# A change to a kernel

A Trainium2 kernel in Tile. Each change is traced through the code before it is run; then its result is given, and at the end why.

## The inputs

From the reference program:

~~~python
D_MODEL = 1024
BATCH = 1
SEQ = 128
DEPTH = 2
DEC_BATCH = 1
DEC_SEQ = 512
PAST_LEN = 256
GRID_W = 64
Q_BLOCK = 128
EPS = 1e-6
ROPE_BASE = 10000.0
MLA_HEADS = 8
MLA_Q_RANK = 256
MLA_KV_RANK = 128
MLA_NOPE = 64
MLA_ROPE = 32
MLA_V = 64
MLA_QK = MLA_NOPE + MLA_ROPE
RET_HEADS = 4
RET_DK = 64
RET_DV = 128
RET_CHUNK = 64
DIFF_HEADS = 4
DIFF_DH = 64
DIFF_W = DIFF_HEADS * 2 * DIFF_DH
RWKV_HEADS = 8
RWKV_HS = 64
RWKV_W = RWKV_HEADS * RWKV_HS
RWKV_W_LORA = 64
RWKV_A_LORA = 64
RWKV_G_LORA = 128
D_FF = 2816
EVEN_SIZES = (MLA_Q_RANK, MLA_KV_RANK, MLA_ROPE, RET_HEADS * RET_DK, RET_HEADS * RET_DK, RET_HEADS * RET_DV, RET_HEADS * RET_DV)
EVEN_IN = sum(EVEN_SIZES)
RWKV_SIZES = (RWKV_W, RWKV_W, RWKV_W, RWKV_W_LORA, RWKV_W_LORA, RWKV_A_LORA, RWKV_A_LORA, RWKV_G_LORA)
RWKV_IN = sum(RWKV_SIZES)
ODD_SIZES = (DIFF_W, DIFF_W, DIFF_W, RWKV_IN)
ODD_IN = sum(ODD_SIZES)
kernel_name = 'hybrid_diffusion_prefix_trunk_step'
~~~

The reference program's inputs, by name, type and shape:

~~~text
x_prompt: float32 [1, 128, 1024]
x_sample: float32 [1, 512, 1024]
cache_mla_ckv: float32 [1, 1, 256, 128]
cache_mla_krope: float32 [1, 1, 256, 32]
state_ret: float32 [1, 1, 2, 4, 64, 128]
cache_diff_k: float32 [1, 1, 256, 4, 2, 64]
cache_diff_v: float32 [1, 1, 256, 4, 128]
state_rwkv: float32 [1, 1, 2, 8, 64, 64]
c: float32 [1, 1024]
c_ctx: float32 [1024]
ada_w: float32 [2, 1024, 6144]
ada_b: float32 [2, 6144]
norm_mix_g: float32 [2, 1024]
norm_ffn_g: float32 [2, 1024]
w_out: float32 [2, 1024, 1024]
ffn_up: float32 [2, 1024, 5632]
ffn_conv_w: float32 [2, 3, 5632]
ffn_conv_b: float32 [2, 5632]
ffn_down: float32 [2, 2816, 1024]
a_w_in: float32 [1, 1024, 1952]
mla_q_norm: float32 [1, 256]
mla_kv_norm: float32 [1, 128]
mla_w_uq: float32 [1, 256, 768]
mla_w_ukv: float32 [1, 128, 1024]
mla_qn: float32 [1, 96]
mla_kn: float32 [1, 96]
ret_decay: float32 [1, 2, 4]
ret_gn: float32 [1, 512]
b_w_in: float32 [1, 1024, 3456]
diff_qn: float32 [1, 64]
diff_kn: float32 [1, 64]
diff_lam: float32 [1, 4, 64]
diff_gn: float32 [1, 512]
rwkv_mu: float32 [1, 1920]
rwkv_w0: float32 [1, 2, 512]
rwkv_w_up: float32 [1, 2, 64, 512]
rwkv_a0: float32 [1, 2, 512]
rwkv_a_up: float32 [1, 2, 64, 512]
rwkv_g_up: float32 [1, 128, 512]
rwkv_k_k: float32 [1, 512]
rwkv_k_a: float32 [1, 512]
rwkv_r_k: float32 [1, 8, 64]
rwkv_gn: float32 [1, 512]
~~~

## The kernel

This version passes the check below. Parts that the changes do not touch are left out, as marked.

~~~python
import math
from contextlib import ExitStack, contextmanager
import numpy as np
import concourse.bass as bass
import concourse.tile as tile
from concourse import mybir
F32 = mybir.dt.float32
F32R = mybir.dt.float32r
I32 = mybir.dt.int32
AF = mybir.ActivationFunctionType
OP = mybir.AluOpType
AX = mybir.AxisListType
PSUM = bass.MemoryType.PSUM
D = 1024
LAT, CTX, TOK, PAST = 512, 128, 640, 256
FF = 2816
NFT = FF // 128
EPS = 1e-6
# ... lines 19 to 25 stand in the diff
    ("cw0", 132), ("cw1", 132), ("cb0", 44), ("cb1", 44), ("qnorm", 2), ("kvnorm", 1),
    ("qn", 1), ("kn", 1), ("qn1", 1), ("kn1", 1), ("retgn", 4), ("diffgn", 4),
    ("mu", 15), ("kk", 4), ("ka", 4), ("rk", 4), ("rgn", 4), ("a0", 8),
]
_ROW = [("qnr", 32), ("knr", 32), ("dqn", 64), ("dkn", 64), ("decay", 8), ("lam", 256)]
_CST = [("cosm", 128), ("sinm", 128), ("reta", 128), ("retb", 128),
        ("qpf", 128), ("qpb", 128), ("kpf", 1), ("kpb", 1)]
_CST2 = [("tri0", 130), ("tri1", 130), ("mask", 128), ("blk2", 2)]
_CST3 = [("st64", 32), ("st128", 32), ("sel", 512)]
def _offs(spec):
    d, o = {}, 0
    for n, w in spec:
        d[n] = (o, w)
        o += w
    return d, o
VOFF, VLEN = _offs(_VEC)
# ... lines 42 to 45 left out
def _rope_tables(rot):
    n = rot // 4
    t = np.arange(LAT)
# ... lines 49 to 85 left out
def _consts3():
    out = np.zeros((128, C3LEN), np.float32)
    st = out[:, C3OFF["st64"][0]:]
    st[:64, 0] = 1.0
    st[64:, 1] = 1.0
    st[:, 32:34] = 1.0 / 128
# ... lines 92 to 96 left out
def _fm(v):
    return np.asarray(v).reshape(-1, 128).T
def _layout(x):
# ... lines 100 to 102 left out
    o["xT"] = np.ascontiguousarray(xs.T.reshape(8, 128, TOK))
# ... lines 104 to 137 left out
    o["ident"] = np.eye(128, dtype=np.float32)
# ... lines 139 to 146 left out
    cq, ckv, kr, rq, rk, rv, rg = np.split(wa, np.cumsum([256, 128, 32, 256, 256, 512]), axis=1)
    o["wa_fm"] = fm_w(np.concatenate([cq, ckv, rq, rk, rg], 1))
    o["wa_tm"] = tm_w(np.concatenate([rv, kr], 1), 272)
    o["w_uq"] = a["mla_w_uq"][0].reshape(2, 128, 768)
    o["w_ukv"] = np.ascontiguousarray(a["mla_w_ukv"][0].reshape(128, 8, 2, 64).transpose(0, 2, 1, 3)).reshape(128, 1024)
    o["ckvT"] = np.ascontiguousarray(a["cache_mla_ckv"][0, 0].T)
# ... lines 153 to 166 left out
    for l in range(2):
        o[f"w_out{l}"] = fm_w(a["w_out"][l])
        o[f"up{l}"] = fm_w(a["ffn_up"][l])
# ... lines 170 to 173 left out
NSTEP = {"dense": 64, "mla_proj": 35, "mla_attn": 61, "retention": 30, "ada_side": 18, "pre": 36, "lb": 32, "lc": 5, "steps": 13}
# ... lines 175 to 178 left out
class Side:
    def __init__(self, gen, tc):
        self.gen, self.tc, self.acc, self.marks = gen, tc, 0.0, [None] * (LAG + 1)
# ... lines 182 to 186 left out
    def step(self):
# ... lines 188 to 190 left out
        if m is not None:
# ... lines 192 to 195 left out
def weave(bg, rate, *parts):
    ev = []
    for i, (g, b, e) in enumerate(parts):
# ... lines 199 to 202 left out
    for _, i in ev:
        n0 = len(bg.traced()) if bg is not None else 0
        next(parts[i][0], None)
        if bg is not None:
            bg.mark(n0)
            bg.acc += rate / len(ev)
            while bg.acc >= 1:
                bg.acc -= 1
                bg.step()
    for g, _, _ in parts:
        for _ in g:
            pass
class Trunk:
    def __init__(self, tc, a, stack):
        self.tc, self.nc, self.a = tc, tc.nc, a
        self.st = stack
        ent = stack.enter_context
        self.cp = ent(tc.tile_pool(name="consts", bufs=1))
        self.sp = ent(tc.tile_pool(name="sp", bufs=6))
        self.dp = ent(tc.tile_pool(name="dram", bufs=2, space=bass.MemoryType.DRAM))
        self.n = 0
        self.jobs, self.cur, self.dma_at, self.split_at = [], 0, 0, 0
        self.raw, self.ready = {}, {}
        self.RA, self.SA = 4, 1
        self.limit = 1 << 30
    def pool(self, name, bufs=1, side="right"):
        return self.tc.tile_pool(name=self.nm(name), bufs=bufs, side=side, reuse_waits="tile")
    def psum(self, name, bufs=1):
# ... lines 231 to 238 stand in the diff
        with self.psum("psp", ps) as self.psp, self.psum("mmp", mm) as self.mmp:
            yield
    def X(self, s):
        return self.xp.tile([128, TOK], F32, name=self.nm(s), tag="x")
    def xload(self, src, eng=None):
        self.x = []
        for k in range(8):
            t = self.xp.tile([128, TOK], F32, name=self.nm("x"), tag="x")
            (eng or self.nc.scalar).dma_start(t, src[k])
            self.x.append(t)
    def spill(self, tiles, tag):
        ds = []
        for i, t in enumerate(tiles):
            d = self.dp.tile([128, TOK], F32, name=self.nm("sp"), tag=f"{tag}{i}")
# ... lines 253 to 255 left out
    @contextmanager
    def tpool(self, n, w=TOK):
        prev = getattr(self, "tp", None)
        with self.pool("tp", n) as p:
            self.tp, pw, self.tw = p, getattr(self, "tw", 0), w
            yield p
        self.tp, self.tw = prev, pw
    def A(self, s="a", dt=F32R, w=TOK):
        t = self.actp.tile([128, TOK], dt, name=self.nm(s), tag="act")
        return t[:, :w]
    def nm(self, s):
        self.n += 1
        return f"{s}{self.n}"
    def T(self, s="t", w=TOK, dt=F32):
        t = self.tp.tile([128, self.tw], dt, name=self.nm(s), tag="t")
        return t[:, :w]
    def W(self, s="w", w=1024, dt=F32):
        t = self.wp.tile([128, 1024], dt, name=self.nm(s), tag="w")
        return t[:, :w]
    def S(self, s, w, tag=None):
        return self.sp.tile([128, w], F32, name=self.nm(s), tag=tag or f"s{w}", bufs=12 if w == 1 else 3)
    def MM(self):
        return self.mmp.tile([128, 1024], F32, name=self.nm("mm"), tag="mm")
    def PS(self, s="ps"):
        return self.psp.tile([128, 512], F32, name=self.nm(s), tag="ps")
    def vec(self, n, j=0, w=1):
        o, _ = VOFF[n]
# ... lines 283 to 289 left out
    def setup(self):
# ... lines 291 to 294 left out
        self.ident = self.cp.tile([128, 128], F32, name="ident")
        nc.scalar.dma_start(self.ident, a["ident"])
# ... lines 297 to 299 left out
        for i, v in enumerate((1.0 / D, 1.0 / 256, 1.0 / 128, 1.0 / 64)):
            nc.gpsimd.memset(self.invd[:, i:i + 1], v)
        self.ada = [self.cp.tile([128, 48, 2], F32, name=f"ada{l}") for l in range(2)]
        self.nx = None
# ... lines 304 to 307 left out
        nc.scalar.activation(th, cT, AF.Tanh, scale=0.5)
# ... lines 309 to 311 left out
    def setup_late(self):
        nc, a = self.nc, self.a
        self.rt = self.cp.tile([128, RLEN], F32, name="rt")
        for t, src in ((self.rt, bass.AP(tensor=a["row"].tensor, offset=a["row"].offset, ap=[[0, 128], [1, RLEN]])), (self.ct, a["cst"])):
            i = nc.sync.dma_start(t, src)
# ... lines 317 to 319 left out
        sel = self.W("sel", 512)
        nc.sync.dma_start(sel, a["cst3"][:, 64:])
        nc.gpsimd.tensor_copy(self.sel.rearrange("p a f -> p (a f)"), sel)
    def job(self, kind, ap, shape):
        self.jobs.append((kind, ap, shape))
    def pump(self, upto_split):
        nc = self.nc
        upto_split = min(upto_split, len(self.jobs), self.limit)
        def fetch(upto):
            while self.dma_at < min(upto, len(self.jobs), self.limit):
                kind, ap, n = self.jobs[self.dma_at]
                t = self.W("raw", n)
# ... lines 332 to 334 left out
        fetch(self.split_at + self.RA)
        while self.split_at < upto_split:
            kind, ap, n = self.jobs[self.split_at]
            t = self.raw.pop(self.split_at)
            if kind == "w":
                hi, lo = self.W("hi", n, F32R), self.W("lo", n, F32R)
                nc.scalar.copy(hi, t)
                nc.vector.tensor_tensor(lo, t, hi.bitcast(F32), op=OP.subtract)
# ... lines 343 to 346 left out
            fetch(self.split_at + self.RA)
    def get(self, ahead=None):
        self.pump(self.cur + 1 + (self.SA if ahead is None else ahead))
        r = self.ready.pop(self.cur)
        self.cur += 1
        return r
    def jobs_fm(self, name, m, k0=0, nk=8):
        ap = self.a[name][m]
        self.job("w", ap[:, k0 * 128:(k0 + nk) * 128], nk * 128)
    def split(self, src, w=TOK, hi_eng="act", lo_eng="dve"):
        hi, lo = self.T("hi", w, F32R), self.T("lo", w, F32R)
        self.split_to(hi, lo, src, hi_eng, lo_eng)
        return hi, lo
    def split_to(self, hi, lo, src, hi_eng="act", lo_eng="dve"):
        nc = self.nc
        if hi_eng == "act":
            nc.scalar.copy(hi, src)
        else:
            nc.vector.tensor_copy(hi, src)
        e = nc.vector if lo_eng == "dve" else nc.gpsimd
        e.tensor_tensor(lo, src, hi.bitcast(F32), op=OP.subtract)
    def fm_tile(self, acts, nks, w=TOK):
        g = self.fm_steps(acts, nks, w)
        while True:
            try:
                next(g)
            except StopIteration as e:
                return e.value
    def fm_steps(self, acts, nks, w=TOK):
        nc = self.nc
        ps = self.MM()
# ... lines 378 to 382 left out
        for nk in nks:
            hi, lo = self.get()
            for k in range(nk):
                ah, al = acts[done]
                ws = slice(k * 128, k * 128 + 128)
                first, last = done == 0, done == total - 1
# ... lines 389 to 399 left out
        for _ in range(n):
# ... lines 401 to 404 left out
    def bcast(self, cols, mm=None):
# ... lines 406 to 410 left out
        for t in range(5):
# ... lines 412 to 415 left out
            for i in range(n):
                nc.tensor.matmul(mm[i * m:i * m + m, ts], cols[:, t, i:i + 1].to_broadcast([128, m]), self.ident, start=True, stop=True,
                                 skip_group_check=True)
        return mm[:, :TOK]
    def fm_rstd(self, accs, inv_cols):
        rv = self.fm_rstd_cols(accs, inv_cols)
        return [self.bcast(rv[:, :, i:i + 1]) for i in range(len(accs))]
    def fm_rstd_cols(self, accs, inv_cols):
        nc = self.nc
        na = len(accs)
        ps = self.PS("sum")
        for i, acc in enumerate(accs):
            for t in range(5):
                nc.tensor.matmul(ps[:, t * na + i:t * na + i + 1], acc[:, t * 128:t * 128 + 128],
                                 self.invd[:, inv_cols[i]:inv_cols[i] + 1], start=True, stop=True)
        x = self.S("ms", 5 * na)
        nc.vector.tensor_scalar(x, ps[:, :5 * na], EPS, None, op0=OP.add)
        r = self.rsqrt(x, 5 * na)
        return r.rearrange("p (t n) -> p t n", t=5)
    def sq_add(self, k):
        nc = self.nc
        if k == 0:
            self.acc = self.np_.tile([128, TOK], F32, name=self.nm("acc"), tag="n")
            nc.scalar.activation(self.acc, self.x[0], AF.Square)
        else:
            s = self.np_.tile([128, TOK], F32, name=self.nm("sq"), tag="n")
            nc.scalar.activation(s, self.x[k], AF.Square)
            nc.vector.tensor_tensor(self.acc, self.acc, s, op=OP.add)
# ... lines 444 to 448 left out
    def ada_group(self, l, g):
        nc = self.nc
        ps = self.PS("ada")
        for k in range(8):
            pieces = [self.get(), self.get()]
            for j in range(4):
                nc.tensor.matmul(ps[32 * j:32 * j + 32, :], self.cs[:, k, :], pieces[j // 2][:, (j % 2) * 512:(j % 2) * 512 + 512],
                                 start=k == 0, stop=k == 7, skip_group_check=True)
            yield
        s = self.W("adas", 512)
        nc.scalar.copy(s, ps)
        pt = self.PS("adat")
        for t in range(4):
            nc.tensor.transpose(pt[:, t * 128:t * 128 + 128], s[:, t * 128:t * 128 + 128], self.ident)
        ab = self.vec(f"ab{l}", 16 * g, 16).rearrange("p (j t) -> p j t", t=4)
        nc.vector.tensor_tensor(
            self.ada[l][:, 16 * g:16 * g + 16, :].rearrange("p (j t) c -> p j t c", t=4),
            pt.rearrange("p (t j c) -> p j t c", t=4, c=32)[:, :, :, 0:2],
            ab[:, :, :, None].to_broadcast([128, 4, 4, 2]), op=OP.add)
        yield
    def ada_half(self, c0):
        nc = self.nc
        ps = self.PS("ada")
        for k in range(8):
            p = self.get(0)
            for j in range(2):
                nc.tensor.matmul(ps[32 * j:32 * j + 32, :], self.cs[:, k, :], p[:, j * 512:j * 512 + 512],
                                 start=k == 0, stop=k == 7, skip_group_check=True)
        s = self.W("adas", 512)
        nc.scalar.copy(s[0:64], ps[0:64])
        pt = self.PS("adat")
        for t in range(4):
            nc.tensor.transpose(pt[:, t * 64:t * 64 + 64], s[0:64, t * 128:t * 128 + 128], self.ident[0:64, 0:64])
        ab = self.vec("ab0", c0, 8).rearrange("p (j t) -> p j t", t=4)
        nc.vector.tensor_tensor(
            self.ada[0][:, c0:c0 + 8, :].rearrange("p (j t) c -> p j t c", t=4),
            pt[:, :256].rearrange("p (t j c) -> p j t c", t=4, c=32)[:, :, :, 0:2],
            ab[:, :, :, None].to_broadcast([128, 2, 4, 2]), op=OP.add)
    def ada_v(self, l, part, k, cond):
        return self.ada[l][:, part * 8 + k, cond:cond + 1]
    def norm_am(self, l, which):
        nc = self.nc
        sc = 1 if which == "m" else 4
        g = self.vec(f"ng{which}{l}", 0, 8)
        am = self.sp.tile([128, 8, 2], F32, name=self.nm("am"), tag="am", bufs=2)
        nc.vector.scalar_tensor_tensor(am, self.ada[l][:, sc * 8:sc * 8 + 8, :], 1.0, g[:, :, None].to_broadcast([128, 8, 2]),
                                       op0=OP.add, op1=OP.mult)
        return am
    def norm_mod(self, side):
        nc = self.nc
        (rb,) = self.fm_rstd([self.acc], [0])
        xr = []
        for k in range(8):
            xr.append(self.T("xr"))
            nc.vector.tensor_tensor(xr[k], self.x[k], rb, op=OP.mult)
        self.ada_half(8)
        am = self.norm_am(0, "m")
        for k in range(8):
            for c, s in ((0, slice(0, LAT)), (1, slice(LAT, TOK))):
                nc.vector.tensor_scalar(xr[k][:, s], xr[k][:, s], am[:, k, c:c + 1], None, op0=OP.mult)
# ... lines 509 to 512 left out
        for k in range(8):
            hi, lo = self.A("hi"), self.A("lo")
            for c, s in ((0, slice(0, LAT)), (1, slice(LAT, TOK))):
                sh = self.ada_v(0, 0, k, c)
                nc.scalar.activation(hi[:, s], xr[k][:, s], AF.Identity, bias=sh)
                nc.vector.scalar_tensor_tensor(lo[:, s], xr[k][:, s], sh, hi[:, s].bitcast(F32), op0=OP.add, op1=OP.subtract)
            h.append((hi, lo))
            if k == 0:
                self.pump(self.cur + 1)
        return h
    def norm_begin(self, l, which, pool):
        nc = self.nc
        am = self.norm_am(l, which)
        sh = self.ada[l][:, (0 if which == "m" else 24):, :][:, 0:8, :]
        shh, shl = (self.sp.tile([128, 8, 2], F32R, name=self.nm(n), tag=n, bufs=2) for n in ("shh", "shl"))
        nc.vector.tensor_copy(shh, sh)
        nc.vector.tensor_tensor(shl, sh, shh.bitcast(F32), op=OP.subtract)
        self.nx = (l, am, (shh, shl), pool, [])
    def norm_k(self, k):
        nc = self.nc
        l, am, shs, pool, h = self.nx
        hi, lo = (pool.tile([128, TOK + 2], F32R, name=self.nm(n), tag="h") for n in ("hhi", "hlo"))
        for c, s in ((0, slice(0, LAT)), (1, slice(LAT, TOK))):
            nc.scalar.activation(hi[:, s], self.x[k][:, s], AF.Identity, scale=am[:, k, c:c + 1])
            nc.vector.scalar_tensor_tensor(lo[:, s], self.x[k][:, s], am[:, k, c:c + 1], hi[:, s].bitcast(F32), op0=OP.mult, op1=OP.subtract)
        for t, sh in zip((hi, lo), shs):
            nc.gpsimd.tensor_copy(t[:, TOK:], sh[:, k])
        h.append((hi, lo))
    def norm_end(self, us, rb):
        nc = self.nc
        h = self.nx[-1]
        self.nx = None
        p0 = self.fm_tile(h, [8], TOK + 2)
        rv = self.fm_rstd_cols([self.acc], [0])
        p1 = self.fm_tile(h, [8], TOK + 2)
        for t0, t1 in ((0, 4), (4, 5)):
            ps = self.PS("rb")
            for t in range(t0, t1):
                nc.tensor.transpose(ps[:, (t - t0) * 128:(t - t0) * 128 + 128], rv[:, t].to_broadcast([128, 128]), self.ident)
            nc.scalar.copy(rb[:, t0 * 128:t1 * 128], ps[:, :(t1 - t0) * 128])
        p2 = self.fm_tile(h, [8], TOK + 2)
        self.fm_norm(h, us[0], rb, p0)
        self.fm_norm(h, us[1], rb, p1)
        self.fm_norm(h, us[2], rb, p2)
        return h
    def fm_norm(self, h, u, rb, ps=None):
        nc = self.nc
        if ps is None:
            ps = self.fm_tile(h, [8], TOK + 2)
        sh = self.sp.tile([128, 2], F32, name=self.nm("shv"), tag="shv", bufs=4)
        nc.vector.tensor_copy(sh, ps[:, TOK:])
        for c, (s, o) in enumerate(((slice(0, LAT), slice(1, 513)), (slice(LAT, TOK), slice(515, 643)))):
            nc.vector.tensor_tensor(u[:, o], ps[:, s], rb[:, s], op=OP.mult)
            nc.scalar.activation(u[:, o], u[:, o], AF.Identity, bias=sh[:, c:c + 1])
    def residual(self, l, part, m, ps, first=True, last=True):
        nc = self.nc
        x = self.x[m]
        for c, s in ((0, slice(0, LAT)), (1, slice(LAT, TOK))):
            nc.vector.scalar_tensor_tensor(x[:, s], ps[:, s], self.ada_v(l, part, m, c), x[:, s], op0=OP.mult, op1=OP.add)
        if last:
            self.sq_add(m)
            if self.nx is not None:
                self.norm_k(m)
    def ffn_jobs(self, l, ada=False):
        ks = [0]
        for b in UP_BLOCKS:
            ks.append(ks[-1] + b)
        seq = []
        nb = len(UP_BLOCKS)
        for b in range(nb):
            for i in range(ks[b], ks[b + 1]):
                if b and i == ks[b]:
                    continue
                seq.append(("u", i))
            if b + 1 < nb:
                seq.append(("u", ks[b + 1]))
# ... lines 589 to 594 stand in the diff
                if k < 8:
# ... lines 596 to 630 stand in the diff
                        nc.vector.scalar_tensor_tensor(ac, u[:, 0:642], cv[:, 0, f:f + 1], ac, op0=OP.mult, op1=OP.add)
                        nc.vector.scalar_tensor_tensor(ac, u[:, 2:644], cv[:, 2, f:f + 1], ac, op0=OP.mult, op1=OP.add)
                        halves.append(ac)
                    ga, gb = halves
                    th = self.T("th", 642)
# ... lines 636 to 653 stand in the diff
    def w_out(self, l, o):
        for m in range(8):
            ps = self.fm_tile(o, [len(o)])
            self.residual(l, 2, m, ps)
    def head_sums(self, sqs, stat, mmt, tile):
        nc = self.nc
        r = mmt()
        st = self.c3[:, 32 * stat:32 * stat + 32]
        for b, e in ((192, 512), (512, 832)):
            for p in range(4):
                nc.tensor.matmul(r[32 * p:32 * p + 32, b:e], st, sqs[p][:, b - 192:e - 192], start=True, stop=True, skip_group_check=True)
        rows = tile(F32)
        nc.scalar.copy(rows, r[:, 192:832])
        tr = mmt()
        for t in range(5):
            nc.tensor.transpose(tr[:, t * 128:t * 128 + 128], rows[:, t * 128:t * 128 + 128], self.ident)
        x = self.S("ms", 40)
        nc.vector.tensor_scalar(x.rearrange("q (t p i) -> q t p i", t=5, p=4),
                                tr[:, :TOK].rearrange("q (t p j) -> q t p j", t=5, p=4)[:, :, :, 0:2], EPS, None, op0=OP.add)
        return self.rsqrt(x, 40)
    def head_rows(self, r, mmt, tile):
# ... lines 675 to 678 left out
        hi = self.sp.tile([128, 40], F32R, name=self.nm("rh"), tag="rh", bufs=2)
        nc.vector.tensor_copy(hi, r)
        hv, rv = (x.rearrange("q (t p i) -> q t p i", t=5, p=4) for x in (hi.bitcast(F32), r))
        nc.vector.tensor_copy(cv[:, :, :, 0:2], hv)
        nc.vector.tensor_tensor(cv[:, :, :, 2:4], rv, hv, op=OP.subtract)
        tr = mmt()
        for t in range(5):
            nc.tensor.transpose(tr[:, t * 128:t * 128 + 128], c[:, t * 128:t * 128 + 128], self.ident)
        rows = tile(F32R)
        nc.scalar.copy(rows, tr[:, :TOK])
        return (rows,)
    def head_bcast(self, rows, p, mmt):
        mm = mmt()
        for b, e in ((192, 512), (512, 832)):
            for i, r in enumerate(rows):
                self.nc.tensor.matmul(mm[:, b:e], self.sel[:, p], r[:, b - 192:e - 192], start=i == 0, stop=i == len(rows) - 1)
        return mm[:, 192:832]
    def even_jobs(self):
        for m in range(3):
            self.jobs_fm("wa_fm", m)
        for g in range(2):
            for k0, nk in ((0, 3), (3, 3), (6, 2)):
                self.job("w", self.a["wa_tm"][g][:, k0 * 272:(k0 + nk) * 272], nk * 272)
        for k in range(2):
            self.job("w", self.a["w_uq"][k], 768)
        self.job("w", self.a["w_ukv"], 1024)
        for m in range(3, 11):
            self.jobs_fm("wa_fm", m)
    def log1p_tab(self, lg, dec):
# ... lines 708 to 712 left out
        nc.scalar.activation(u, ab, AF.Exp, scale=-1.0)
# ... lines 714 to 723 left out
    def even_mix(self, side):
        nc = self.nc
        dram = lambda n, sh: self.dp.tile(sh, F32, name=n, tag=n)
        D = dict(q=dram("mq", [5, 96, 1024]), k=dram("mk", [7, 96, 1024]), v=dram("mv", [7, 128, 512]), g=dram("rg", [4, 128, TOK]))
        with self.pool("e0") as self.ep, self.tpool(6) as self.ta:
# ... lines 729 to 731 left out
            v = [self.ep.tile([128, 512], F32, name=f"rv{i}") for i in range(5)]
            with self.tpool(4):
                rq, rk = ([self.T(n) for _ in range(2)] for n in ("rq", "rk"))
                with self.tpool(14):
# ... lines 736 to 738 left out
                with self.pool("mp") as mp:
                    self.RA = 1
                    wq = [self.get(0) for _ in range(3)]
                    weave(None, 0, (self.dense(h, rq, rk, D, mp), *W1[:2]), (self.mla_proj(cqn, ccs, kr, wq, D, mp), *W1[2:]))
                    del h, wq, cqn
                    self.RA = 4
                with self.pool("mt", 2) as mp, self.pool("rt", 4) as rp:
                    o = [(self.A("ohi"), self.A("olo")) for _ in range(4)]
                    ro = []
                    weave(None, 0, (self.mla_attn(D, o, mp), *W2[:2]), (self.retention(rq, rk, v, D, ro, rp), *W2[2:4]), (side, *W2[4:]))
            for t in ro:
                hi, lo = self.A("ohi"), self.A("olo")
                self.split_to(hi, lo, t)
                o.append((hi, lo))
        return o
    def dense(self, h, rq, rk, D, mp):
        nc = self.nc
        for m in range(8):
            ps = yield from self.fm_steps(h, [8])
            if m < 2:
                nc.scalar.copy(rq[m], ps)
            elif m < 4:
                nc.scalar.mul(rk[m - 2], ps, 0.125)
            else:
                t = mp.tile([128, TOK], F32, name=self.nm("rg"), tag="rg", bufs=2)
                nc.scalar.activation(t, ps, AF.Tanh, scale=0.5)
# ... lines 765 to 769 left out
    def even_in(self, h, v, kr, side):
        nc, a = self.nc, self.a
        cq = []
        for m in range(3):
            ps = self.fm_tile(h, [8])
            t = self.T("cq")
            nc.scalar.copy(t, ps)
            cq.append(t)
            if m == 0:
                for _ in side:
                    pass
        sq = [self.T("csq") for _ in range(3)]
# ... lines 782 to 784 left out
        for g in range(2):
            ws = [self.get(0) for _ in range(3)]
            for t in range(5):
                ps = self.PS("rv")
                n = 0
                for bi, nk in enumerate((3, 3, 2)):
                    hi, lo = ws[bi]
                    for k in range(nk):
                        ah, al = h[bi * 3 + k]
# ... lines 794 to 827 left out
        hi, lo = self.get(0)
# ... lines 829 to 862 left out
    def mla_proj(self, cqn, ccs, kr, wq, D, mp):
# ... lines 864 to 886 left out
        for tt in range(5):
# ... lines 888 to 891 left out
            for g in range(2):
                n = 0
                for k in range(2):
                    hi, lo = wq[k]
                    ah, al = cqn[k]
# ... lines 897 to 905 left out
            src = cqn[2]
# ... lines 907 to 939 left out
    def softmax_p(self, sc, n, scale, tag="mx"):
# ... lines 941 to 943 left out
        nc.vector.tensor_scalar(mx, mx, scale, None, op0=OP.mult)
        p = self.W("p", n)
        nc.scalar.activation(p, sc, AF.Exp, bias=mx, scale=scale, accum_out=sm)
        nc.vector.reciprocal(sm, sm)
        return p, sm
    def mla_attn(self, D, o, mp):
        nc = self.nc
        scale = 96 ** -0.5
# ... lines 952 to 961 left out
        def s1(p, qt, kv):
# ... lines 963 to 980 left out
        def s2(p, qt, kv, ps):
# ... lines 982 to 1015 left out
    def retention(self, rq, rk, v, D, ro, rp):
# ... lines 1017 to 1027 left out
        nc.scalar.activation(cd, lgp, AF.Exp, scale=128.0)
# ... lines 1029 to 1114 left out
        al = lambda dt: self.A("hr", dt)
# ... lines 1116 to 1132 left out
            def tile(s, w, bufs, dt=F32):
                return qp.tile([128, w], dt, name=self.nm(s), tag=s, bufs=bufs)
# ... lines 1135 to 1213 left out
    def odd_in(self, hp):
        nc, a = self.nc, self.a
        self.xs = self.spill(self.x, "xs")
        dram = lambda n, sh: self.dp.tile(sh, F32, name=n, tag=n)
        D = dict(q=dram("dq", [2, 2, 4, 64, 5, 128]), k=dram("dk", [2, 2, 4, 64, 7, 128]), v=dram("dv", [5, 128, 512]),
                 vt=dram("dvt", [2, 5, 128, 512]), y=dram("dy", [128, 4, TOK]), o=dram("do", [3, 128, TOK]), u=dram("du", [2, 4, 128, TOK]),
                 f=dram("df", [5, 128, 1664]), wd=dram("dwd", [128, TOK]))
        with self.pool("wd") as wp:
            self.rwkv_in(D, wp)
        return D
# ... lines 1224 to 1260 left out
    def diff_attn(self, D, ap, scp, trp):
        nc, a = self.nc, self.a
        nlam = self.diff_lam(ap)
        scale = 64 ** -0.5
# ... lines 1265 to 1284 left out
        def s1(q, k, qt, so):
# ... lines 1286 to 1308 left out
        def s2(w, v, qt, o, so, ms):
# ... lines 1310 to 1358 left out
    def rwkv_in(self, D, wp):
# ... lines 1360 to 1364 left out
        us = [wp.tile([128, 644], F32, name=f"ru{i}") for i in range(3)]
# ... lines 1366 to 1382 left out
        rb = wp.tile([128, TOK], F32, name="rb")
        am = self.nx[1]
# ... lines 1385 to 1437 left out
    def rwkv_kk(self, ks, store, wp):
# ... lines 1439 to 1449 left out
        al = lambda dt: self.A("hr", dt)
# ... lines 1451 to 1458 left out
    RTAG = {"fs": (1664, 2), "hq": (1792, 8), "t": (512, 7), "kb": (768, 2), "w": (1024, 3), "f": (512, 3), "sv": (512, 4), "g": (256, 7), "pe": (8, 6), "ys": (256, 2), "yv": (256, 2)}
    def R(self, s, w=512, tag="t"):
        n, bufs = self.RTAG[tag]
# ... lines 1462 to 1480 left out
    def rwkv_scan(self, F, D, kp, bg):
# ... lines 1482 to 1497 left out
        st = a["srw"].rearrange("p (d q v) -> p d q v", d=2, q=4)
# ... lines 1499 to 1565 left out
        for _ in bg.gen:
            pass
    def rwkv_out(self, D, rp, o):
# ... lines 1569 to 1578 left out
        al = lambda dt: self.A("hr", dt)
# ... lines 1580 to 1608 left out
    def rw_pre(self, F, f, d, tt, L, hs, ex):
        nc = self.nc
        lo, hi = slice(0, 64), slice(64, 128)
        ts = slice(tt * 128, tt * 128 + 128)
        wp = self.PS("wp")
        nc.tensor.matmul(wp, f["wx"][0:65], F["wup"][d][0:65, :], start=True, stop=True)
        lw = self.R("lw")
        nc.scalar.activation(lw, wp, AF.Tanh, scale=0.5)
# ... lines 1617 to 1627 left out
        nc.scalar.activation(ix, lpv, AF.Exp, scale=-1.0)
# ... lines 1629 to 1631 left out
        am = self.PS("am").rearrange("p (a t) -> p a t", a=4)
# ... lines 1633 to 1647 left out
        bp = self.PS("bp")[:, :128]
# ... lines 1649 to 1657 left out
        kkv, rv = (self.rw_view(f[n], d) for n in ("kk", "r"))
        mk = self.c2v("mask")[:, None, :].to_broadcast([128, 4, 128])
        HQ = []
        kbs = []
        for q in range(2):
            hq = self.R("hq", 1792, "hq")
            st = [hq[:, i * 512:i * 512 + 512].rearrange("p (a c) -> p a c", a=4) for i in range(2)]
            kt = hq[:, 1024:1536].rearrange("p (s a f) -> p s a f", s=2, a=4)
            rb = hq[:, 1536:1792].rearrange("p (a c) -> p a c", a=4)
# ... lines 1667 to 1740 left out
    def rw_leaf_c(self, L, X11, zb):
        nc = self.nc
        for hs in range(2):
            ps = self.PS("lf")
            tp, zp = ps[:, 0:256], ps[:, 256:512]
            X11h = self.R("X11h", 256, "g")
            for h in range(2):
                r1 = slice(h * 64, h * 64 + 32)
                nc.scalar.copy(X11h[r1].rearrange("p (s c a) -> p a s c", s=8, a=2), X11[r1, :, hs * 8:hs * 8 + 8])
            for s in range(8):
                for h in range(2):
                    r1, r2 = slice(h * 64, h * 64 + 32), slice(h * 64 + 32, h * 64 + 64)
                    nc.tensor.matmul(tp[r2, s * 32:s * 32 + 32], L[r1, hs * 8 + s, 32:64], X11h[r1, s * 32:s * 32 + 32],
                                     start=True, stop=True, skip_group_check=True, tile_position=(h * 64, h * 64 + 32))
            yield
            tt = self.R("tt", 256, "g")
            for h in range(2):
                r2 = slice(h * 64 + 32, h * 64 + 64)
                nc.scalar.copy(tt[r2], tp[r2])
            for s in range(8):
                for h in range(2):
                    r1, r2 = slice(h * 64, h * 64 + 32), slice(h * 64 + 32, h * 64 + 64)
                    nc.tensor.matmul(zp[r1, s * 32:s * 32 + 32], tt[r2, s * 32:s * 32 + 32], zb[r2, hs * 8 + s, 32:64],
                                     start=True, stop=True, skip_group_check=True, tile_position=(h * 64 + 32, h * 64))
            yield
            for h in range(2):
                r1 = slice(h * 64, h * 64 + 32)
                nc.vector.tensor_scalar(zb[r1, hs * 8:hs * 8 + 8, 32:64], zp[r1].rearrange("p (s c) -> p s c", s=8), -1.0, None, op0=OP.mult)
    def rw_v(self, D, d, tt, q):
        nc = self.nc
        SV = self.R("SV", 512, "sv").rearrange("p (a s v) -> p a s v", a=4, s=2)
        for half in (slice(64, 128), slice(0, 64)):
# ... lines 1773 to 1775 left out
    def rw_step(self, F, D, H, zb, d, tt, q, SV, nxt, sc, g):
        nc = self.nc
        lo, hi = slice(0, 64), slice(64, 128)
        HQ, pec, hs = H
        st, kt, rb = HQ[q]
        pe = pec[:, :, q]
        parts = ((lo, 0), (hi, 1))
        need = nxt is not None or g == 0
        gy = up = F["pa"][d]
        yp = F["yp"][d]
        yv = self.y_load(D, d, tt, q) if g else None
        for p in range(4):
            for rw, s in parts:
                nc.tensor.matmul(gy[rw, p], st[s][:, p, 0:64], SV[:, p, s, :], start=True, stop=True, skip_group_check=True)
        G = self.R("G", 256, "g").rearrange("p (a v) -> p a v", a=4)
        nc.scalar.copy(G, gy)
        for p in range(4):
            for rw, s in parts:
                nc.tensor.matmul(yp[rw, p], SV[:, p, s, :], st[s][:, p, 64:128], start=p == 0, stop=False, skip_group_check=True)
        yield
        for p in range(4):
            for rw, s in parts:
                nc.tensor.matmul(up[rw, p], zb[rw, hs * 8 + q * 4 + p], G[rw, p], start=True, stop=True, skip_group_check=True)
        for rw, s in parts:
            nc.scalar.mul(SV[rw, :, s, :], up[rw], -1.0)
        yield
        if need:
            sp = gy
            for p in range(4):
                for rw, s in parts:
                    nc.tensor.matmul(sp[rw, p], kt[:, s, p], SV[:, p, s, :], start=True, stop=True, skip_group_check=True)
# ... lines 1807 to 1809 left out
            nc.vector.tensor_tensor(new, new, pe[:, :, None].to_broadcast([128, 4, 64]), op=OP.mult)
            sc[d] = new
            if nxt is None:
                nc.sync.dma_start(self.a["srw_o"][:, d * 256:d * 256 + 256], new.rearrange("p a v -> p (a v)"))
            else:
                for rw, s in parts:
                    nc.scalar.copy(nxt[rw, :, s, :], new[rw])
        yield
        for p in range(4):
            for rw, s in parts:
                nc.tensor.matmul(yp[rw, p], SV[rw, p, s, :], rb[rw, p], start=False, stop=True, skip_group_check=True)
        t0 = tt * 128 + 64 * (1 - q if d else q)
        ys = self.R("ys", 256, "ys").rearrange("p (a t) -> p a t", a=4)
        if t0 not in self.ydone:
            self.ydone.add(t0)
            nc.scalar.copy(ys[:, :, ::-1] if d else ys, yp)
            nc.sync.dma_start(D["y"][:, :, t0:t0 + 64], ys)
            return
        if yv is None:
            yv = self.y_load(D, d, tt, q)
        r = slice(None, None, -1 if d else 1)
        nc.vector.tensor_tensor(ys[:, :, r], yp, yv[:, :, r], op=OP.add)
        nc.sync.dma_start(D["y"][:, :, t0:t0 + 64], ys)
    def y_load(self, D, d, tt, q):
        t0 = tt * 128 + 64 * (1 - q if d else q)
        if t0 not in self.ydone:
            return None
        yv = self.R("yv", 256, "yv").rearrange("p (a t) -> p a t", a=4)
        self.nc.sync.dma_start(yv, D["y"][:, :, t0:t0 + 64])
        return yv
    def run(self):
        nc = self.nc
        self.xp = self.st.enter_context(self.pool("xp", 8, "left"))
        std = self.st.enter_context(ExitStack())
        std.enter_context(self.std())
        self.setup()
        for i in (1, 0):
            if i == 0:
                self.job("w", self.a["w_ukv"], 1024)
            for k in range(8):
                self.job("a", self.a["ada"][0, k * 128:k * 128 + 128, i * 1024:i * 1024 + 1024], 1024)
        self.even_jobs()
        self.ada_jobs(0, 1)
        self.ada_jobs(0, 2)
        for m in range(8):
            self.jobs_fm("w_out0", m)
        seq0 = self.ffn_jobs(0, ada=True)
        self.odd_jobs()
        self.limit = len(self.jobs)
        for k in (0, 4):
            for m in range(8):
                self.jobs_fm("w_out1", m, k, 4)
        seq1 = self.ffn_jobs(1)
# ... lines 1863 to 1868 stand in the diff
            side = ada_side(0, (1, 2))
# ... lines 1870 to 1896 stand in the diff
    with ExitStack() as st:
        Trunk(tc, a, st).run()
def _unpack(r):
    xs = np.ascontiguousarray(r["yT"].reshape(D, TOK).T)
    y_s, y_p = xs[None, :LAT], xs[None, LAT:]
    ckv = r["ckv"].T[None, None]
    kr = r["krope"][None, None]
    sret = r["sret_o"].reshape(2, 64, 2, 2, 128).transpose(2, 3, 0, 1, 4).reshape(1, 1, 2, 4, 64, 128)
    dk = r["dk_o"].reshape(1, 1, 128, 4, 2, 64)
    dv = r["dv_o"].reshape(1, 1, 128, 4, 128)
    srw = r["srw_o"].reshape(2, 64, 2, 4, 64).transpose(2, 3, 0, 4, 1).reshape(1, 1, 2, 8, 64, 64)
    return tuple(np.ascontiguousarray(v) for v in (y_p, y_s, ckv, kr, sret, dk, dv, srw))
def kernel(**inputs):
    import concourse.bacc as bacc
    from concourse.bass_utils import run_bass_kernel_spmd
# ... lines 1912 to 1920 left out
~~~

## The check

Each version is built for the chip and then run in the instruction-level simulator with its race detector on. The run must end, and the outputs must be finite and agree with the reference within bounds. A version can fail by a data race, a semaphore race, a deadlock, NaN or inf, wrong values, a read of memory that it has not written, or a refusal by the build. The simulator fills memory that was never written with NaN and refuses most reads of bytes that still belong to an earlier tile. Tile gives a tile its slot at its first write; tiles of one tag take their slots in the order in which the code first writes them, while other ready work may be reordered; a deadlock over slots is found when the kernel is built. The race detector takes semaphore waits and drains, with what follows from them, as order. Queue order serves between TensorE's matmuls and transposes, except in the row-tile case below; on another engine it does not order a compute instruction's write after an earlier compute instruction's read, whatever the distance. It also counts as data races, when nothing orders them, two engines on one PSUM bank and 32-partition quadrant, reads included; two matmuls from different row tiles of one tiling mode into one bank and quadrant; and two Pool instructions in which different Q7 cores both read or both write the same 16 partitions, the cores being counted from each operand's start partition. A wait on an engine's compute instruction covers its earlier compute instructions. Most reads of SBUF or PSUM bytes last written under another tensor's name are refused, padding included.

## Change 1, to the kernel above

~~~diff
--- before.py
+++ after.py
@@ -19,7 +19,7 @@
 GRID_W = 64
 LAM_INIT = 0.8 - 0.6 * math.exp(-0.3)
 M0 = 192
-UP_BLOCKS = (6, 6, 5, 5)
+UP_BLOCKS = (4, 4, 4, 4, 3, 3)
 RW_ORDER = (4, 5, 6, 7, 12, 13, 0, 1, 2, 3, 14, 8, 9, 10, 11)
 _VEC = [
     ("cT", 16), ("ngm0", 8), ("ngm1", 8), ("ngf0", 8), ("ngf1", 8), ("ab0", 48), ("ab1", 48),
@@ -231,8 +231,11 @@
         return self.tc.tile_pool(name=self.nm(name), bufs=bufs, space=PSUM)
     @contextmanager
     def std(self):
-        with self.pool("wp", 12, "left") as self.wp, self.pool("actp", 16, "left") as self.actp, \
-                self.pool("npool", 3, "left") as self.np_:
+        with self.pool("wp", 12, "left") as self.wp, self.pool("npool", 3, "left") as self.np_:
+            yield
+    @contextmanager
+    def acts(self):
+        with self.pool("actp", 16, "left") as self.actp:
             yield
     @contextmanager
     def banks(self, mm, ps):
@@ -589,6 +592,10 @@
             for m in range(8):
                 seq.append(("d", b, m, ks[b], ks[b + 1] - ks[b]))
         na = 0
+        def up(i):
+            for f in (i, NFT + i):
+                self.job("a", self.a[f"up{l}"][f], 1024)
+        up(0)
         for j, s in enumerate(seq):
             if j > 1 and ada and na < 27:
                 g, k = divmod(na, 9)
@@ -596,35 +603,144 @@
                     self.ada_jobs(1, g, k)
                 na += 1
             if s[0] == "u":
-                self.jobs_fm(f"up{l}", s[1])
-                self.jobs_fm(f"up{l}", NFT + s[1])
+                if s[1] + 1 < NFT:
+                    up(s[1] + 1)
             else:
                 self.jobs_fm(f"down{l}", s[2], s[3], s[4])
         return seq
+    def up_ops(self):
+        nc = self.nc
+        g, u = self.get(), self.get()
+        a11, a12, a21, a22 = g[:, :512], g[:, 512:], u[:, :512], u[:, 512:]
+        def op(src):
+            t = self.W("op", 1024, F32R)
+            self.split_to(t[:, :512], t[:, 512:], src)
+            return t[:, :512], t[:, 512:]
+        o = {1: op(a11), 2: op(a12)}
+        s = self.W("s12")
+        s1, s2 = s[:, :512], s[:, 512:]
+        nc.vector.tensor_tensor(s1, a21, a22, op=OP.add)
+        nc.vector.tensor_tensor(s2, s1, a11, op=OP.subtract)
+        o[6] = op(s2)
+        s = self.W("s34")
+        s3, s4 = s[:, :512], s[:, 512:]
+        nc.vector.tensor_tensor(s3, a11, a21, op=OP.subtract)
+        o[7] = op(s3)
+        o[5] = op(s1)
+        nc.vector.tensor_tensor(s4, a12, s2, op=OP.subtract)
+        o[3] = op(s4)
+        o[4] = op(a22)
+        return o
+    def ffn_norm(self, l, hp):
+        nc = self.nc
+        rv = self.fm_rstd_cols([self.acc], [0])
+        rb = self.T("rb")[:, :TOK]
+        for t0, t1 in ((0, 4), (4, 5)):
+            ps = self.PS("rb")
+            for t in range(t0, t1):
+                nc.tensor.transpose(ps[:, (t - t0) * 128:(t - t0) * 128 + 128], rv[:, t].to_broadcast([128, 128]), self.ident)
+            nc.scalar.copy(rb[:, t0 * 128:t1 * 128], ps[:, :(t1 - t0) * 128])
+        am = self.norm_am(l, "f")
+        slots = [self.hb] * 12 + [hp] * 16
+        def op(src):
+            t = slots.pop().tile([128, 644], F32R, name=self.nm("h"), tag="h")
+            self.split_to(t[:, :322], t[:, 322:], src)
+            return t[:, :322], t[:, 322:]
+        h = {}
+        for k in (0, 1, 2, 3, 4, 5, 6, 7):
+            xr = self.T("xr", TOK)
+            nc.vector.tensor_tensor(xr, self.x[k], rb, op=OP.mult)
+            h[k] = self.fa.tile([128, 644], F32, name=self.nm("hn"), tag="act")
+            for c, w in ((0, 1), (513, 2), (643, 1)):
+                nc.gpsimd.memset(h[k][:, c:c + w], 0.0)
+            for c, (s, o) in enumerate(((slice(0, LAT), slice(1, 513)), (slice(LAT, TOK), slice(515, 643)))):
+                nc.scalar.activation(h[k][:, o], xr[:, s], AF.Identity, scale=am[:, k, c:c + 1], bias=self.ada_v(l, 3, k, c))
+            if k == 3:
+                b = {1: [op(h[i][:, :322]) for i in range(4)]}
+        b11, b12 = ([h[i][:, o:o + 322] for i in range(4)] for o in (0, 322))
+        b21, b22 = ([h[i + 4][:, o:o + 322] for i in range(4)] for o in (0, 322))
+        b[2] = [op(t) for t in b21]
+        t12 = [self.T("t12", 644) for _ in range(4)]
+        t1, t2 = ([t[:, o:o + 322] for t in t12] for o in (0, 322))
+        for i in range(4):
+            nc.vector.tensor_tensor(t1[i], b12[i], b11[i], op=OP.subtract)
+            nc.vector.tensor_tensor(t2[i], b22[i], t1[i], op=OP.subtract)
+        b[6] = [op(t) for t in t2]
+        for i in range(4):
+            nc.vector.tensor_tensor(b12[i], b22[i], b12[i], op=OP.subtract)
+        b[7] = [op(t) for t in b12]
+        b[5] = [op(t) for t in t1]
+        b[3] = [op(t) for t in b22]
+        for i in range(4):
+            nc.vector.tensor_tensor(b21[i], b21[i], t2[i], op=OP.subtract)
+        b[4] = [op(t) for t in b21]
+        return b
+    def bank(self):
+        return self.bp.tile([128, 512], F32, name=self.nm("bk"), tag="b")
+    def product(self, ps, w, act, first=True):
+        nc = self.nc
+        hi, lo = w
+        for k in range(4):
+            ws = slice(k * 128, k * 128 + 128)
+            ah, al = act[k]
+            for j, (wt, at) in enumerate(((hi, ah), (hi, al), (lo, ah))):
+                nc.tensor.matmul(ps, wt[:, ws], at, start=first and k == 0 and j == 0, stop=k == 3 and j == 2, skip_group_check=True)
+    def up_pair(self, o, b, us):
+        nc = self.nc
+        ug, uu = us
+        v = [self.vp.tile([128, 322], F32, name=self.nm("v"), tag="v") for _ in range(3)]
+        p1, p2, p7 = (self.bank()[:, :322] for _ in range(3))
+        self.product(p1, o[1], b[1])
+        nc.scalar.copy(v[0], p1)
+        self.product(p2, o[2], b[2])
+        nc.vector.tensor_tensor(ug[:, :322], p2, v[0], op=OP.add)
+        self.product(p1, o[6], b[6], first=False)
+        nc.scalar.copy(v[1], p1)
+        self.product(p7, o[7], b[7])
+        self.product(p1, o[5], b[5], first=False)
+        nc.scalar.copy(v[2], p1)
+        nc.vector.tensor_tensor(uu[:, 322:], p7, v[2], op=OP.add)
+        self.product(p1, o[3], b[3], first=False)
+        nc.scalar.copy(ug[:, 322:], p1)
+        self.product(p7, o[4], b[4], first=False)
+        nc.vector.tensor_tensor(uu[:, :322], p7, v[1], op=OP.add)
+    def down_tile(self, acts, l, m, last):
+        nc = self.nc
+        hi, lo = self.get()
+        ps = [self.bank()[:, :320] for _ in range(2)]
+        n = len(acts)
+        for k, (ah, al) in enumerate(acts):
+            ws = slice(k * 128, k * 128 + 128)
+            for j, (wt, at) in enumerate(((hi, ah), (hi, al), (lo, ah))):
+                for i in range(2):
+                    nc.tensor.matmul(ps[i], wt[:, ws], at[:, i * 320:i * 320 + 320], start=k == 0 and j == 0, stop=k == n - 1 and j == 2)
+        x = self.x[m]
+        for i, a, e, c in ((0, 0, 320, 0), (1, 320, LAT, 0), (1, LAT, TOK, 1)):
+            nc.vector.scalar_tensor_tensor(x[:, a:e], ps[i][:, a - i * 320:e - i * 320], self.ada_v(l, 5, m, c), x[:, a:e], op0=OP.mult, op1=OP.add)
+        if last:
+            self.sq_add(m)
+            if self.nx is not None:
+                self.norm_k(m)
     def ffn(self, l, seq, hp, side=None):
         nc = self.nc
-        tc = self.tc
-        with self.tpool(7, 644), self.pool("ffn") as fp:
-            us = [fp.tile([128, 644], F32, name=f"u{l}{i}") for i in range(3)]
-            rb = fp.tile([128, TOK], F32, name=f"rb{l}")
-            for u in us:
-                for c in (0, 513, 514, 643):
-                    nc.gpsimd.memset(u[:, c:c + 1], 0.0)
+        with self.psum("bk", 7) as self.bp, self.psum("psp", 1) as self.psp, self.tpool(5, 644), self.pool("ffn") as fp, \
+                self.pool("hb", 12) as self.hb,                 self.pool("fa", 10, "left") as self.fa, self.pool("fv", 3) as self.vp:
             cv = self.vec(f"cw{l}", 0, 132).rearrange("p (t f) -> p t f", t=3)
-            h = self.norm_end(us, rb)
+            ops = self.up_ops()
+            b = self.ffn_norm(l, hp)
             acts = {}
-            nu = 0
             for j, s in enumerate(seq):
                 if j > 1 and side is not None:
                     next(side, None)
                 if s[0] == "u":
                     i = s[1]
+                    us = [fp.tile([128, 644], F32, name=self.nm("u"), tag="u", bufs=3) for _ in range(2)]
+                    cur, ops = ops, None
+                    self.up_pair(cur, b, us)
+                    if i + 1 < NFT:
+                        ops = self.up_ops()
                     halves = []
-                    for f in (i, NFT + i):
-                        u = us[nu % 3]
-                        if nu > 2:
-                            self.fm_norm(h, u, rb)
-                        nu += 1
+                    for f, u in zip((i, NFT + i), us):
                         ac = self.T("ac", 642)
                         nc.scalar.activation(ac, u[:, 1:643], AF.Identity, scale=cv[:, 1, f:f + 1],
                                              bias=self.vec(f"cb{l}", f))
@@ -636,18 +752,17 @@
                     nc.scalar.activation(th, ga, AF.Tanh, scale=0.5)
                     nc.vector.scalar_tensor_tensor(th, th, 1.0, ga, op0=OP.add, op1=OP.mult)
                     nc.vector.scalar_tensor_tensor(th, th, 0.5, gb, op0=OP.mult, op1=OP.mult)
-                    hi, lo = self.A("ahi"), self.A("alo")
+                    hi, lo = (self.fa.tile([128, 644], F32R, name=self.nm(n), tag="act")[:, :TOK] for n in ("ahi", "alo"))
                     for d, q in ((slice(0, LAT), slice(0, LAT)), (slice(LAT, TOK), slice(LAT + 2, TOK + 2))):
                         nc.scalar.copy(hi[:, d], th[:, q])
                         nc.vector.tensor_tensor(lo[:, d], th[:, q], hi[:, d].bitcast(F32), op=OP.subtract)
                     acts[i] = (hi, lo)
                 else:
-                    _, b, m, k0, nk = s
-                    if l == 0 and b == len(UP_BLOCKS) - 1 and m == 0:
-                        del h
+                    _, bk, m, k0, nk = s
+                    if l == 0 and bk == len(UP_BLOCKS) - 1 and m == 0:
+                        del b
                         self.norm_begin(1, "m", hp)
-                    ps = self.fm_tile([acts[k] for k in range(k0, k0 + nk)], [nk])
-                    self.residual(l, 5, m, ps, last=b == len(UP_BLOCKS) - 1)
+                    self.down_tile([acts[k] for k in range(k0, k0 + nk)], l, m, bk == len(UP_BLOCKS) - 1)
                     if m == 7:
                         for k in range(k0, k0 + nk):
                             del acts[k]
@@ -1863,6 +1978,8 @@
         def ada_side(l, gs):
             for g in gs:
                 yield from self.ada_group(l, g)
+        acts = std.enter_context(ExitStack())
+        acts.enter_context(self.acts())
         with self.banks(2, 4):
             for k in range(8):
                 self.sq_add(k)
@@ -1870,27 +1987,34 @@
             o = self.even_mix(side)
             for _ in side:
                 pass
-        oc = self.st.enter_context(self.pool("oc"))
+        with self.banks(3, 2):
+            self.w_out(0, o)
+            del o
+        acts.close()
+        with self.pool("hp", 16) as hp:
+            self.ffn(0, seq0, hp, ada_side(1, (0, 1, 2)))
+            acts.enter_context(self.acts())
+            with self.banks(3, 2):
+                D = self.odd_in(hp)
+        std.close()
+        oct = self.st.enter_context(ExitStack())
+        oc = oct.enter_context(self.pool("oc"))
         self.c2 = oc.tile([128, C2LEN], F32, name="c2")
         nc.scalar.dma_start(self.c2, self.a["cst2"])
         self.bsum = oc.tile([128, TOK], F32, name="bsum")
-        with self.banks(3, 2), self.pool("hp", 16) as hp:
-            self.norm_begin(0, "f", hp)
-            self.w_out(0, o)
-            del o
-            self.ffn(0, seq0, hp, ada_side(1, (0, 1, 2)))
-            D = self.odd_in(hp)
-        std.close()
         self.rwkv(D)
         std.enter_context(self.std())
+        acts = std.enter_context(ExitStack())
+        acts.enter_context(self.acts())
         self.limit = 1 << 30
         with self.banks(3, 2):
             o = self.odd_out(D)
-            with self.pool("hp", 16) as hp:
-                self.norm_begin(1, "f", hp)
-                self.w_out(1, o)
-                del o
-                self.ffn(1, seq1, hp)
+            oct.close()
+            self.w_out(1, o)
+            del o
+        acts.close()
+        with self.pool("hp", 16) as hp:
+            self.ffn(1, seq1, hp)
         for k in range(8):
             nc.sync.dma_start(self.a["yT"][k], self.x[k])
 def trunk(tc, a):
~~~

### Trace

1. The diff, in its order.
- `UP_BLOCKS` goes from 4 blocks to 6, summing to 22.
- `std()` loses `actp`, which moves to `acts()`.
- `ffn_jobs` queues each up pair as raw `"a"` jobs, one pair ahead of its use.
- `up_ops` makes weight operands in tag "w" (12 slots). `ffn_norm` fills h tiles in `hp` (16) and `hb` (12).
- `bank`, `product`, `up_pair` and `down_tile` use PSUM tag "b" (7 banks); `psp` gets 1.
- `ffn` uses `tpool(5, 644)`, `u` x3, `fa` x10 and `fv` x3.
- `run` reorders pools; `oc` opens later and closes earlier.

2. Is the seven-product scheme right? S1=a21+a22, S2=S1-a11, S3=a11-a21, S4=a12-S2. T1=b12-b11, T2=b22-T1, T3=b22-b12, and b[4] holds b21-T2, which is minus T4. `ug[:, :322]` = P1+P2. p1 then gains P6 (v[1]), P5 (v[2]) and P3, so `ug[:, 322:]` = P1+P6+P5+P3. `uu[:, 322:]` = P7+v[2]. `uu[:, :322]` = P7+P4'+v[1]. All four are the correct quadrants. In `ffn_norm`, T3 overwrites b12 only after T1 is formed, and b21 is overwritten after b[2] is formed. The algebra closes.

3. Accumulation: `product(p1, o[6], b[6], first=False)` has no start flag. The Trainium skill's PSUM page says such a matmul adds where the bits are set. The first product set them on the same 322 columns, and engine reads leave them alone. Each `bank()` tile is its own 2 KiB bank (322 fp32 = 1288 bytes), so no other group's start clears them. The copies between products are ordered by dependency tracking. 7+1 banks make 8.

4. Unwritten bytes: h columns 0, 513, 514 and 643 are memset, and 1..512 and 515..642 are written, so all 644 are covered. The u tile's two halves are written whole. `ac` reads 0:642, 1:643 and 2:644, all inside. `down_tile` reads acts columns 0..639, all written through :TOK.

5. Slots of `fa` (10): 8 h tiles. Later, at the first down block, acts 0..3 take 8 and act 4 takes 2, which makes 10. h tiles are released once b is built. For `hp`/`hb`: 7 x 4 = 28 = 16+12; `pop` gives hp first. `norm_begin(1, "m", hp)` comes after the last `up_pair`. T tags: four t12 tiles with the earlier rb/xr gone, in 5 slots. These close.

6. Space: the listed pools (wp 49152, npool 7680, xp 20480, h 28x2592=72576, fa 25920, fv 3936, tp 12960, u 7776) sum to 200480 bytes. Of about 212,800 that leaves about 12,300 for consts and `sp`, some of whose allocations stand in left-out lines. The total cannot be formed; a small risk of a refusal remains.

7. Tag "w", 12 slots. What does `up_ops` hold? g, u, s12, s34 and seven `op` tiles. Between plain up steps an op tile is free as soon as its product runs, because the next `up_pair`'s banks can be first written at once. That case moves on.

8. What happens when down tiles follow? The seq places u(ks[b+1]) and then eight d. At that u, `up_pair(cur, b, us)` runs and then `ops = self.up_ops()` builds the operands for the next i, before the eight `down_tile` calls. Those seven tiles are read only by the `up_pair` after all eight. Could that `up_pair` be pulled forward? Its p1 is a tag "b" tile, and the down tiles' banks have the same tag and are written earlier in the code, so its first write must follow theirs. The operands therefore stay put until the last down bank has been written.

9. What do the down jobs need? `jobs_fm` gives kind "w". `pump` calls `fetch(self.split_at + self.RA)` with RA = 4, so raws d(k+1)..d(k+4) are first written before `hi, lo = self.W("hi", ...), self.W("lo", ...)` of d(k+1). `even_mix` sets RA back to 4, and the printed lines of `ffn` and `w_out` do not change it.
Held while d(k+1) is split: 7 operands + 4 raws = 11; hi makes 12; lo needs a 13th. Raw d(k+1) is read by the subtract that writes lo. Raws d(k+2)..d(k+4) wait for later hi/lo of the same tag. The operands wait for banks behind down tiles that need this lo. The already split d(k) pair is free after its matmuls and is not counted.

10. Do the ada jobs break the run in layer 0? Ada pieces are kind "a" and are read by `ada_group` directly, so they can be released without a later W tile. In the first blocks they sit between down jobs and loosen the window. `na < 27` ends at j = 29. With j: u0..u4 = 0..4, d = 5..12, u5..u8 = 13..16, d = 17..24, u9..u12 = 25..28, d = 29..36. The third down block (j = 29..36) therefore has eight consecutive "w" jobs, with the operands of i = 13 held. The case of step 9 is met in full.

11. It may bite earlier, in `up_ops` for i = 13 (called at j = 28). After `u = self.get()` the d0 pair is split and raws d1..d4 are fetched. With d0's pair already consumed: 4 raws, g, u, o1, o2, s12, o6, s34, o7 = 12, and `o[5] = op(s1)` is the 13th. g is still needed for a12, u for a22, s12 for s1 and s2, s34 for S4, and o1..o7 sit behind the down banks. Nothing frees a slot. Layer 1 has no ada jobs at all and meets it at its first block.

12. Does the passing budget agree with this count? `even_in` holds at most two earlier pairs (4) while splitting a third: 4+4+2 = 10. `mla_proj` lowers RA to 1 while wq holds 6. Both fit 12, so the count matches the constants. The old `ffn` held no operands across down tiles.

13. Ranking: the numerics, PSUM flags and coverage close. The space total is open, but the pool sizes look fitted. The "w" slot cycle follows from code order and holds on every schedule, so the build is expected to find a deadlock over slots.

Verdict before the run: it deadlocks (chance of passing: 12 in 100).

### Result

The version deadlocked.

~~~text
DeadlockException: Deadlock detected!
Tile lo1032_5284 (needed by I-5286, InstTensorTensor from kernel.py::345) is waiting for a slot of tag 'w' of pool 'wp2' (bufs=12); all of that tag's slots are held by hi1031_5283, op988_5064, op989_5067, op991_5073, op993_5078, op994_5081, op995_5085, op996_5088, raw1023_5238, raw1026_5244, raw1027_5250, raw1030_5281.
If the tiles on a line above must be live at the same time, raise bufs= for their tag or give some of them another tag.
  line 2041, in kernel: with tile.TileContext(nc, schedule_with_timeline_sim=True) as tc:
~~~

## Trying a fix

Step 9 found this fault. The message's holders are its seven operands (`op988` to `op996`), its four raws (`raw1023`, `raw1026`, `raw1027`, `raw1030`) and `hi1031`; `lo1032` is the thirteenth tile for 12 slots. `RA` of 4 beside the operands held across `down_tile` must fall to 3.

~~~diff
--- before.py
+++ after.py
@@ -726,4 +726,5 @@
         with self.psum("bk", 7) as self.bp, self.psum("psp", 1) as self.psp, self.tpool(5, 644), self.pool("ffn") as fp, \
                 self.pool("hb", 12) as self.hb,                 self.pool("fa", 10, "left") as self.fa, self.pool("fv", 3) as self.vp:
+            self.RA = 3
             cv = self.vec(f"cw{l}", 0, 132).rearrange("p (t f) -> p t f", t=3)
             ops = self.up_ops()
@@ -767,4 +768,5 @@
                         for k in range(k0, k0 + nk):
                             del acts[k]
+        self.RA = 4
     def w_out(self, l, o):
         for m in range(8):
~~~

With three raws the worst split holds 7 + 3 + hi + lo = 12, an exact fit, and the earlier pair can still leave through its matmuls. While `up_ops` builds operands, three raws leave room for o5 once s4 has freed g. The `adas` tile finds at most eleven. No memory is added. `RA` returns to 4 before `odd_in`. The space total and later code, which the deadlock may have hidden, remain the main risks. Chance of passing: 66 in 100.

The patched version passed the check.

The run confirms that three raws suffice in the simulator; the patched version was not run on a chip. The patch cures the fault for the check and gives up one prefetched raw in `ffn`. Nothing tested the restoring line alone. "must fall to 3" is too strict: by the count, 2 also fits. "once s4 has freed g" is not needed in the case of step 11: with three raws, o5 is there the twelfth tile while g is still held.

## Why change 1 failed

Slots of one tag go out in first-write order, by the check's rules, and return only when every access to their tile, read or write, has finished. So tiles held across a run of jobs, the raws fetched ahead and the pair being split must fit the tag together. Before the change, `ffn` held no "w" operands across its down tiles, so a depth of 4 had room.

On a chip. The build stops while the instructions are being ordered, so no program exists and nothing reaches a chip.

The trace in hindsight. The forecast was right, and step 9 decided it, though the four raws need not all be down weights where ada jobs lie between.

Step 12 is false: "`mla_proj` lowers RA to 1". `self.RA = 1` stands in `even_mix`, before the weave.

Step 10 guessed the place, that the ada pieces "loosen the window" until the third block. The names raw1026 and raw1027 are consecutive, so no hi/lo pair was made between them. An "a" job was therefore popped there, which makes an earlier block of layer 0 likely. Step 10 is also false in saying that ada pieces can be released without a later W tile. At the end of a group `ada_group` copies its only `psp` bank into `self.W("adas", 512)`, a tile of tag "w", and the next group's pieces wait for that bank.

Step 11's stop inside `up_ops` was not the first met: all seven ops had slots. Its "Nothing frees a slot" is false by the code. The subtract into `s4` needs only g and s12 and writes s34, which already has its slot, so it can run before `o[5]` and free g.

The space doubt of step 6 rested on left-out lines. The patched version, with the same pools, settles it by passing.

To carry over. When operand tiles are prepared ahead of a run of other jobs that share their slot tag, add the tiles held across the run to the prefetch depth and to the pair being split, and compare the sum with `bufs`. A fetched tile may be left out of the sum only where its readers can finish without a later tile of that tag.
